# A change to a kernel

A Trainium2 kernel in Tile. Each change is traced through the code before it is run; then its result is given, and at the end why.

## The inputs

From the reference program:

~~~python
D_MODEL = 1024
BATCH = 1
SEQ = 512
DEPTH = 1
N_HEADS = 8
N_KV_HEADS = 2
HEAD_DIM = 64
GQA_GROUP = N_HEADS // N_KV_HEADS
ATTN_DIM = N_HEADS * HEAD_DIM
KV_DIM = N_KV_HEADS * HEAD_DIM
WINDOW = 128
ATTN_BLOCK = 128
ROT_DIM = HEAD_DIM // 4
ROPE_THETA = 500000.0
CONV_DIM = D_MODEL // 2
CONV_WIDTH = 3
SPLIT_SIZES = (ATTN_DIM, KV_DIM, KV_DIM, CONV_DIM, CONV_DIM, CONV_DIM, D_MODEL, D_MODEL)
PROJ_WIDTH = sum(SPLIT_SIZES)
SPLIT_POINTS = tuple(int(v) for v in np.cumsum(SPLIT_SIZES)[:-1])
N_GROUPS = 4
EXPERTS_PER_GROUP = 8
N_EXPERTS = N_GROUPS * EXPERTS_PER_GROUP
TOP_K = 2
D_FF_EXPERT = D_MODEL // 4
MOE_BLOCK = 128
NORM_EPS = 1e-6
MASK_VALUE = -1e30
DEPTH_2 = 2
GRID_W = 64
Q_BLOCK = 128
ROPE_THETA_2 = 10000.0
EPS = 1e-6
A_HEADS = 8
A_KV_HEADS = 2
B_HEADS = 8
B_Q_RANK = 384
B_KV_RANK = 256
B_NOPE = 64
B_ROPE = 32
B_V = 64
C_HEADS = 16
C_WIN_ROWS = 8
C_WIN_COLS = 16
D_FF = 4 * D_MODEL
A_Q = A_HEADS * HEAD_DIM
A_KV = A_KV_HEADS * HEAD_DIM
def setup_inputs(seed=0):
    out = dict(first_inputs(seed))
    for name, value in second_inputs(seed + 1).items():
        if name != "x":
            out[name + "_2"] = value
    return out
def setup_inputs(seed=0):
    import zlib
    import numpy as np
    out = dict(_drawn_inputs(seed))
    spreads = {}
    factors = {'q_norm_g': 7.567,
     'k_norm_g': 8.0,
     'attn_sink': 8.0,
     'b_router_group': 7.907,
     'b_router_expert': 5.142,
     'norm_mix_2': 4.155,
     'ev_a_q_norm_2': 8.0,
     'ev_a_k_norm_2': 8.0,
     'ev_b_q_norm_2': 8.0,
     'ev_b_kv_norm_2': 8.0,
     'od_rpb_2': 7.115}
    for name, (base, spread) in spreads.items():
        noise = np.random.default_rng([zlib.crc32(name.encode()), seed]).standard_normal(out[name].shape)
        drawn = base * np.exp(spread * noise) if base else spread * noise
        out[name] = __import__('jax').numpy.asarray(drawn.astype(out[name].dtype))
    for name, factor in factors.items():
        out[name] = (out[name] * factor).astype(out[name].dtype)
    return out
~~~

## The kernel

This version passes the check below. Parts that the changes do not touch are left out, as marked.

~~~python
from contextlib import ExitStack
import numpy as np
import concourse.bass as bass
import concourse.tile as tile
from concourse import mybir
F32 = mybir.dt.float32
F32R = mybir.dt.float32r
BF = mybir.dt.bfloat16
I32 = mybir.dt.int32
AF = mybir.ActivationFunctionType
OP = mybir.AluOpType
AX = mybir.AxisListType
T = 512
D = 1024
NB = 8
# ... lines 16 to 18 left out
NSPL = 4
SPL = 512
class Row:
    def __init__(self, tiles):
        self.tiles = tiles
        self.w = tiles[0].shape[1]
    def __getitem__(self, ix):
        a, b = ix[1].start, ix[1].stop
        return self.tiles[a // self.w][ix[0], a % self.w:b - a // self.w * self.w]
class Core:
    def __init__(self, ctx, tc, aps):
        self.tc, self.nc, self.a = tc, tc.nc, aps
        self.ctx = ctx
        self.const = ctx.enter_context(tc.tile_pool(name="const", bufs=1))
        self.slab = ctx.enter_context(tc.tile_pool(name="slab", bufs=1))
        self.wp = ctx.enter_context(tc.tile_pool(name="wp", bufs=1))
        self.xs = ctx.enter_context(tc.tile_pool(name="xs", bufs=1, side="right"))
        self.wr = ctx.enter_context(tc.tile_pool(name="wr", bufs=1, side="right"))
        self.tmp = ctx.enter_context(tc.tile_pool(name="tmp", bufs=1, side="right"))
        self.ps = ctx.enter_context(tc.tile_pool(name="ps", bufs=1, space=bass.MemoryType.PSUM))
# ... lines 39 to 43 left out
        self.rings = [[raw, NRAW, 0], None, None, None, None, None, None]
        self.n_split = 0
        self.cur = 0
        self.turns = 0
# ... lines 48 to 72 left out
    def _dma(self, most=None, queue=None):
        queue = queue or self.nc.sync
        while self.n_dma < (most or len(self.jobs)):
            ap, ring = self.jobs[self.n_dma]
# ... lines 77 to 93 left out
    def _split(self, upto):
        nc = self.nc
        while self.n_split < len(self.groups) and self.n_split <= upto:
            j, off, n, w, split, last = self.groups[self.n_split]
            if not split or j not in self.raw:
                break
            r = self.raw[j][:, off:off + n]
            if self.n_split in self.keep:
                h, l = self.keep[self.n_split]
            else:
                h = self.wp.tile([128, SPL], F32R, name="wh", tag="wh", bufs=NSPL)
                l = self.wp.tile([128, SPL], F32R, name="wl", tag="wl", bufs=NSPL)
            nc.scalar.copy(h[:, :n], r)
            self.spl[self.n_split] = (h, l)
            self.lows.append((self.n_split, l[:, :n], r, h[:, :n], j if last else None))
            self.n_split += 1
    def _lows(self, upto=None):
        while self.lows and (upto is None or self.lows[0][0] <= upto):
            _, l, r, h, j = self.lows.pop(0)
            self.nc.vector.tensor_sub(l, r, h)
            if j is not None:
                self._free(j)
# ... lines 116 to 141 left out
        self.rings[2] = [take, 2, 0]
# ... lines 143 to 145 left out
    def pool(self, es, name, side="left"):
        return es.enter_context(self.tc.tile_pool(name=name, bufs=1, side=side, reuse_waits="tile"))
    def bank(self, tag="acc"):
        bufs = {"acc": 2, "S": 3, "T": 2, "O": 1}[tag]
        return self.ps.tile([128, 512], F32, name="ps" + tag, tag=tag, bufs=bufs)
    def t512(self, dt=F32, tag="t", bufs=7, pool=None):
        return (pool or self.tmp).tile([128, 512], dt, name=tag, tag=tag, bufs=bufs)
    def run(self, main):
        n = 0.0
        for _ in main:
# ... lines 156 to 182 left out
    def mm3(self, acc, wh, wl, xh, xl, first, last):
        nc = self.nc
        nc.tensor.matmul(acc, wh, xh, start=first, stop=False)
        nc.tensor.matmul(acc, wh, xl, start=False, stop=False)
        nc.tensor.matmul(acc, wl, xh, start=False, stop=last)
    def block(self, nk, xh, xl, acc, first=True, last=True, x0=0, ahead=NSPL - 1):
        for k in range(nk):
            wh, wl = self.blk_w(ahead)
# ... lines 191 to 251 left out
    def norm_tokens(self, s, n=D):
        if isinstance(s, list):
            t = s[1]
            self.more_sums(s[2], t, False, True)
            m = s[0].shape[1] // 128
        else:
            t = self.bank("T")
            self.token_sums(s, self.ones[:, 0:1], 1, t, 0)
            m = 4
        return self.rstd(t[:, :m], m, n)
# ... lines 262 to 264 left out
        r = self.tmp.tile([128, 4], F32, name="rcol", tag="rcol", bufs=3)[:, :m]
# ... lines 266 to 289 left out
    def square(self, s, x, d, dve=False):
        if d == 0:
            self.nc.scalar.activation(s[0] if isinstance(s, list) else s, x, AF.Square)
            return
        q = self.t512()[:, :x.shape[1]]
        if dve:
            self.nc.vector.tensor_mul(q, x, x)
        else:
            self.nc.scalar.activation(q, x, AF.Square)
        if isinstance(s, list) and d == NB - 1:
            t = self.bank("T")
            self.more_sums(s[0], t, True, False)
            s += [t, q]
        else:
            s = s[0] if isinstance(s, list) else s
            self.nc.gpsimd.tensor_add(s, s, q)
GAINS = dict(norm1=0, norm2=8, mix0=16, mix1=24, ffn0=32, ffn1=40, final=48, q=56, k=57, aq=58, ak=59,
             bq=60, bkv=63, convw=65, convb=77, sink=81)
NGAIN = 89
def setup(c):
    nc, a = c.nc, c.a
    c.gains = c.const.tile([128, NGAIN], F32, name="gains")
# ... lines 312 to 315 left out
    c.cst = cst = c.const.tile([128, 384], F32, name="cst")
    c.ident, c.ones, c.blk = cst[:, 0:128], cst[:, 128:256], cst[:, 256:384]
# ... lines 318 to 322 left out
def ffn(c, X, H, L, s, finish, halves=False):
    nc = c.nc
    c.mark("ffn")
    with c.tc.tile_pool(name="ffn", bufs=1, reuse_waits="tile") as pool:
# ... lines 327 to 450 left out
class Heads:
    def __init__(self, c, n, cos, sin, mask):
        self.c, self.n, self.cos, self.sin, self.mask = c, n, cos, sin, mask
        self.bank = c.bank("O")
    def take(self, acc, g, b, write):
# ... lines 456 to 458 left out
        nc.scalar.activation(z, acc, AF.Copy, scale=g)
# ... lines 460 to 469 left out
        def add(t1, t2):
# ... lines 471 to 526 left out
def pairs_attn(c, units, scores, scale, pv, sink=None, lag=2, ready=None):
# ... lines 528 to 560 left out
    def sums(d, u):
# ... lines 562 to 567 left out
        d["rs"] = c.at.tile([128, 4, 2], F32, name="rs", tag="rs", bufs=2)
# ... lines 569 to 584 left out
    exps, turns, ends, end = [], [], [], None
# ... lines 586 to 636 left out
        self.c, self.V, self.vcol, self.oh, self.ol, self.room = c, V, vcol, oh, ol, room
# ... lines 638 to 681 left out
def window(c):
# ... lines 683 to 693 left out
    for d in range(NB):
        g0 = GAINS["norm1"] + d
# ... lines 696 to 700 left out
    pool2 = c.pool(es1, "win2", "right")
    qst = pool2.tile([128, 4, 2, T], F32R, name="qst")
    oh, ol = qst[:, :, 0], qst[:, :, 1]
# ... lines 704 to 748 left out
    def evac(acc, out=None):
# ... lines 750 to 752 left out
    def conv(j, x, y):
# ... lines 754 to 757 left out
        def mid():
            nc.scalar.activation(cv, u, AF.Identity, bias=G[:, GAINS["convb"] + j:GAINS["convb"] + j + 1], scale=cw(1))
# ... lines 760 to 864 left out
def load_res(c, xr, res):
    for d, t in xr.items():
        c.nc.gpsimd.dma_start(t, res(d))
    return xr
def outproj(c, mh, ml, done, start, norm, nn, early=4):
# ... lines 870 to 875 left out
        for acc in accs:
            yield from c.block(1, mh, ml, acc, first=k == 0, last=False, x0=k)
    for d in range(2, early):
# ... lines 879 to 881 left out
        yield from c.block(7, mh, ml, accs[d], last=False)
# ... lines 883 to 886 left out
    for acc in accs:
        yield from c.block(1, mh, ml, acc, first=False, x0=7)
    for d in range(NB):
        if d < early:
# ... lines 891 to 915 left out
def l0(c, nn, accs, res, norm):
    nc, a, G = c.nc, c.a, c.gains
# ... lines 918 to 920 left out
    pool2 = c.pool(es, "ev2")
    qa = pool2.tile([128, 4, 2, T], F32R, name="qa")
    ob = pool2.tile([128, 4, 2, T], F32R, name="ob")
    es1 = ExitStack()
    pool = c.pool(es1, "ev")
    c.at, c.pbufs, c.pw = pool, 3, 512
# ... lines 927 to 935 left out
    def scores_a(u, hh, i, nm, p):
# ... lines 937 to 941 left out
        nc.vector.tensor_scalar(nm, nm, st["nf"][:, i, h:h + 1], None, op0=OP.mult)
# ... lines 943 to 946 left out
    def scores_b(u, hh, i, nm, p):
# ... lines 948 to 955 left out
        nc.vector.tensor_scalar(nm, nm, st["nfb"][:, i:i + 1], None, op0=OP.mult)
        return t, T
    def latent(n, g0, tag, keep, after):
        ss = c.tmp.tile([128, T], F32, name="ss", tag="ss", bufs=1)
        for m in range(n):
            acc = c.bank()
            yield from c.block(8, H, L, acc)
            c.square(ss, acc, m)
            keep(m, acc, G[:, g0 + m:g0 + m + 1])
        def scale():
# ... lines 966 to 968 left out
            nc.vector.tensor_mul(r2, st["rcol"], st["rcol"])
            v = c.few((4,))
            nc.vector.tensor_mul(v, t[:, :4], r2)
            nc.vector.tensor_scalar(v, v, 1.0 / (128 * n), EPS, op0=OP.mult, op1=OP.add)
            o = pool.tile([128, 4], F32, name=tag)
            nc.gpsimd.tensor_mul(o, c.rsqrt(v, (4,), pool=True), st["rcol"])
# ... lines 975 to 978 left out
    def keep_kv(m, acc, g):
        zkv[m] = c.t512(tag="z", bufs=4, pool=pool)
# ... lines 981 to 994 left out
    def stats():
        st["rcol"] = c.norm_tokens(s)
    def rows():
        st["rstd"] = c.row_tile(st["rcol"])
    def keep_k(r):
        st["k"] = r
    def scales():
        f = heads.scales(st["rcol"])
        st["f"] = pool.tile([128, 4, 8], F32, name="fq")
        st["nf"] = pool.tile([128, 4, 8], F32, name="nfq")
        nc.gpsimd.tensor_scalar(st["f"], f[:, :, 2:], 0.125, None, op0=OP.mult)
        nc.gpsimd.tensor_scalar(st["nf"], f[:, :, 2:], -0.125, None, op0=OP.mult)
# ... lines 1007 to 1009 left out
    def main():
        c.ratio = 2.2
        for m in range(6):
# ... lines 1013 to 1022 left out
            elif m == 1:
                v_tokens(c, acc, VA, st["rcol"])
# ... lines 1025 to 1035 left out
        acc = c.bank()
        yield from c.block(8, H, L, acc)
        z = c.t512(tag="z", bufs=4, pool=pool)
        kb[0] = c.slab.tile([128, 4, 2, T], F32R, name="kb0", tag="H")
        kb[1] = c.slab.tile([128, 4, 2, T], F32R, name="kb1", tag="L")
        def rope_k(acc=acc, z=z):
            r, o = slice(64, 128), slice(0, 64)
            t = c.t512()
# ... lines 1044 to 1052 left out
        nc.vector.tensor_scalar(st["fb"], st["rq"], bsc, None, op0=OP.mult)
        nc.vector.tensor_scalar(st["nfb"], st["rq"], -bsc, None, op0=OP.mult)
        for m in range(4):
# ... lines 1056 to 1058 left out
            for x, k in to:
                nc.scalar.copy(k[:, 0], x)
            for x, k in to:
                c.later(1, lambda x=x, k=k: nc.vector.tensor_sub(k[:, 1], x, k[:, 0]))
        w = [c.blk_w(NSPL - 2), c.blk_w(NSPL - 2)]
        c.mark("l0 wait")
        def up(u, ahead):
            q = pool.tile([128, 2, 2, T], F32R, name="qb", tag="qb", bufs=2)
            for hh in range(2):
                acc = c.bank()
                yield from c.block(3, cq[:, 0], cq[:, 1], acc, ahead=ahead)
                z = c.t512(tag="z", bufs=4, pool=pool)
# ... lines 1071 to 1083 left out
        for i in range(4):
            acc = c.bank()
            for k in range(2):
                x = [ckv[:, part, k, i * 128:i * 128 + 128] for part in range(2)]
                wh, wl = w[k]
                nc.tensor.matmul(acc, x[0], wh, start=k == 0, stop=False)
                nc.tensor.matmul(acc, x[0], wl, start=False, stop=False)
                nc.tensor.matmul(acc, x[1], wh, start=False, stop=k == 1)
                yield
            nc.scalar.copy(VB[:, i], acc)
# ... lines 1094 to 1096 left out
        for u in range(1, 4):
            while u >= 2 and c.started < u - 1:
                yield
            yield from up(u, NSPL - 1)
        yield from outproj(c, Cat(qa[:, :, 0], ob[:, :, 0]), Cat(qa[:, :, 1], ob[:, :, 1]),
                           lambda: 4 + pv.done, lambda: after_attn(c, es, es1, res), norm, nn)
# ... lines 1103 to 1106 left out
def after_attn(c, es, es1, res):
    xr = load_res(c, {d: c.t512() for d in range(2)}, res)
    es1.close()
    t = c.pool(es, "xr").tile([128, NB - 2, T], F32, name="xr")
    xr.update(load_res(c, {d: t[:, d - 2] for d in range(2, NB)}, res))
    return c.xs.tile([128, NB, T], F32, name="x", tag="X"), xr
# ... lines 1113 to 1167 left out
def l1(c, nn, res, norm):
    nc, a, G = c.nc, c.a, c.gains
# ... lines 1170 to 1172 left out
    pool2 = c.pool(es, "od2")
    oh = pool2.tile([128, 8, T], F32R, name="oh")
    ol = pool2.tile([128, 8, T], F32R, name="ol")
    es1 = ExitStack()
    pool = c.pool(es1, "od")
    c.at, c.pbufs, c.pw = pool, 4, 256
# ... lines 1179 to 1181 left out
    for x in qs:
        for o in (0, 576, 1152):
            nc.gpsimd.tensor_sub(x[:, o:o + 64], c.ident[:, :64], c.ident[:, :64])
    msk = pool.tile([128, 32], F32, name="msk")
    nc.scalar.dma_start(msk, a["odmask"])
    V = c.xs.tile([128, 4, D], F32, name="V", tag="X")
# ... lines 1188 to 1196 left out
    def bias(h):
# ... lines 1198 to 1201 left out
        nc.gpsimd.tensor_tensor(m[:, :256].rearrange("p (c r) -> p c r", r=8), b, msk[:, :, None].to_broadcast([128, 32, 8]),
                                op=OP.add)
# ... lines 1204 to 1206 left out
    def scores(u, hh, i, nm, sm):
# ... lines 1208 to 1217 left out
        nc.vector.tensor_tensor_reduce(out=sm[:, :w], in0=p[:, :w], in1=bms[h][:, m0:m0 + w], scale=1.0,
                                       scalar=-3e38, op0=OP.add, op1=OP.max, accum_out=nm)
        nc.vector.tensor_scalar(nm, nm, -1.0, None, op0=OP.mult)
# ... lines 1221 to 1223 left out
    def main():
        load_bias(0)
        bias(0)
        for half in range(2):
            accs = [c.bank(t) for t in (("S", "S", "S", "acc"), ("acc", "T", "T", "O"))[half]]
            for k in range(8):
                wh, wl = c.blk_w()
                for i in range(4):
                    x = [y[:, k, i * 128:i * 128 + 128] for y in (H, L)]
                    nc.tensor.matmul(accs[i], x[0], wh, start=k == 0, stop=False)
                    nc.tensor.matmul(accs[i], x[0], wl, start=False, stop=False)
                    nc.tensor.matmul(accs[i], x[1], wh, start=False, stop=k == 7)
                if half == 0 and k == 2:
                    st["rcol"] = c.norm_tokens(s)
                if half == 0 and k == 5:
                    st["rstd"] = c.row_tile(st["rcol"])
            for i in range(4):
                nc.scalar.activation(V[:, i, half * 512:half * 512 + 512], accs[i], AF.Copy,
                                     scale=st["rcol"][:, i:i + 1])
        pv = GridPV(c, V, lambda u, hh: (2 * u + hh) * 64, oh, ol, room)
        c.side.append(pairs_attn(c, range(8), scores, lambda u, hh, i: 1.0, pv, ready=lambda u: u in qk))
        c.mark("l1 pairs")
        for u in range(8):
# ... lines 1247 to 1250 left out
            z = c.t512()
            nc.vector.scalar_tensor_tensor(z, acc, 0.125, st["rstd"], op0=OP.mult, op1=OP.mult)
# ... lines 1253 to 1256 left out
            z = c.t512()
# ... lines 1258 to 1261 left out
        yield from outproj(c, oh, ol, lambda: pv.done, lambda: after_attn(c, es, es1, res), norm, nn)
# ... lines 1263 to 1277 left out
    return o
def l1_constants():
    qc = np.repeat(np.arange(16), 8)[:, None]
    kc = np.arange(32)[None]
    return {"odmask": np.where((kc >= qc) & (kc < qc + 16), 0, NEG).astype(np.float32)}
NE = 32
NP = 16
CAP = 64
NI = 12
NS = 14
DROWS = 4
def moe_jobs(c):
    gs = {}
    order = moe_order()
    def piece(i, *ring):
        n = order[i]
        w = c.a["e_w"][n // 3]
        o = 2 * (n % 3)
        if len(ring) == 1:
            gs[n] = c.add_job(w[o:o + 2].rearrange("e p n -> p e n"), [(4096, 1)], split=False, ring=ring[0])
        else:
            gs[n] = sum((c.add_job(w[o + e], [(2048, 1)], split=False, ring=ring[e]) for e in range(2)), [])
    rooms = [(2,), (3,), (2,), (1,), (1,), (0, 0), (0, 4)]
    piece(0, 2)
    piece(4, 2)
    yield
    for i, ring in ((5, (1,)), (6, (1,)), (7, (0, 0)), (2, (6, 6)), (1, (5, 5)), (3, (3,)), (8, (0, 4))):
        piece(i, *ring)
    for i in range(9, len(order)):
        ring = rooms.pop(0)
        if ring == (3,) and i > order.index(3 * NS - 1):
            ring = rooms.pop(0)
        rooms.append(ring)
        piece(i, *ring)
    for n in order:
        c.groups += gs[n]
    yield
def moe_order():
    o = []
    for p in range(NP + 1):
        if p < NP:
# ... lines 1319 to 1322 left out
class Moe:
    def __init__(self, c):
# ... lines 1325 to 1327 left out
        self.turns = 0
        self.xg = {}
# ... lines 1330 to 1332 left out
        self.wr = pool.tile([128, 8, 36], F32, name="wr")
        nc.sync.dma_start(self.wr, a["w_r"])
        nc.sync.dma_start(self.rb, a["rbias"])
        nc.sync.dma_start(self.mc, a["mcst"])
        c.rings[1] = [lambda: pool.tile([128, 4096], F32, name="ew", tag="ew", bufs=2), 2, 0]
        c._dma()
        self.wh = pool.tile([128, 8, 36], F32R, name="wrh")
        self.wl = pool.tile([128, 8, 36], F32R, name="wrl")
# ... lines 1341 to 1345 left out
        self.info = pool.tile([128, 4, NP, NI], BF, name="info")
        nc.gpsimd.memset(self.info[:, :, :, 11:12], 0.0)
        self.tok = pool.tile([128, 4, 2], BF, name="tok")
        nc.gpsimd.tensor_copy(self.tok, self.mc[:, 652:660].rearrange("p (b t) -> p b t", t=2))
        self.d4, self.d8 = self.mc[:, 640:644], self.mc[:, 644:652]
        self.hrows = c.dram.tile([T, D], F32, name="hrows")
    def norm(self):
        c, nc = self.c, self.c.nc
        s = [c.tmp.tile([128, T], F32, name="ss", tag="ss", bufs=1)]
        self.lacc = c.bank("O")
        c.split(self.wr, self.wh, self.wl)
        g0 = GAINS["norm2"]
        def done(d, xd):
            h, l = c.t512(F32R), c.t512(F32R)
            if d == NB - 1:
                c.square(s, xd, d)
            c.split(xd, h, l, c.gains[:, g0 + d:g0 + d + 1])
            if d < NB - 1:
                c.square(s, xd, d)
            else:
                self.rcol = c.norm_tokens(s)
            def pe():
                c.mm3(self.lacc[:36], self.wh[:, d], self.wl[:, d], h, l, d == 0, d == NB - 1)
                if d == NB - 1:
                    self.lg = c.t512()
                    nc.scalar.copy(self.lg[:36], self.lacc[:36])
                if d < DROWS:
                    self.row(d, xd)
            c.later(4, pe)
        return None, None, s, done
    def row(self, d, xd):
        c, nc = self.c, self.c.nc
        t = c.bank("T")
        for b in range(4):
            nc.tensor.transpose(t[:, b * 128:b * 128 + 128], xd[:, b * 128:b * 128 + 128], c.ident)
        hr = c.t512()
        nc.scalar.copy(hr, t)
        nc.scalar.dma_start(self.hrows.rearrange("(b p) d -> p b d", p=128)[:, :, d * 128:d * 128 + 128],
                            hr.rearrange("p (b d) -> p b d", d=128))
    def small(self, name, *shape, dt=F32):
        return self.pool.tile([128, *shape], dt, name=name)
    def first(self, name, src, mx, desc, n):
        nc = self.c.nc
        v = self.small(name + "v", 4, n)
        nc.vector.tensor_tensor(v, src, mx[:, :, None].to_broadcast([128, 4, n]), op=OP.is_equal)
        nc.vector.tensor_mul(v, v, desc[:, None, :].to_broadcast([128, 4, n]))
        vm = self.small(name + "m", 4)
        nc.vector.tensor_reduce(vm, v, axis=AX.X, op=OP.max)
        o = self.small(name + "o", 4, n)
        nc.vector.tensor_tensor(o, v, vm[:, :, None].to_broadcast([128, 4, n]), op=OP.is_equal)
        return o
    def route(self, X):
        c, nc = self.c, self.c.nc
        rcol = self.rcol
        t = c.bank("S")
        for b in range(4):
            nc.tensor.transpose(t[:, b * 36:b * 36 + 36], self.lg[:36, b * 128:b * 128 + 128], c.ident[:36, :36])
        for d in range(DROWS, NB):
            self.row(d, X[:, d])
        LT = self.small("LT", 4, 36)
        nc.vector.tensor_mul(LT, t[:, :144].rearrange("p (b e) -> p b e", e=36),
                             rcol[:, :, None].to_broadcast([128, 4, 36]))
        nc.vector.tensor_add(LT, LT, self.rb[:, None, :].to_broadcast([128, 4, 36]))
        gl, el = LT[:, :, 0:4], LT[:, :, 4:36]
        gm = self.small("gm", 4)
        nc.vector.tensor_reduce(gm, gl, axis=AX.X, op=OP.max)
        eg = self.small("eg", 4, 4)
        nc.vector.tensor_sub(eg, gl, gm[:, :, None].to_broadcast([128, 4, 4]))
        og = self.first("og", gl, gm, self.d4, 4)
        sel = self.small("sel", 4, 32)
        ogx = og[:, :, :, None].to_broadcast([128, 4, 4, 8])
        nc.vector.tensor_mul(sel.rearrange("p b (g e) -> p b g e", e=8), el.rearrange("p b (g e) -> p b g e", e=8), ogx)
        ei = self.small("ei", 4, 8)
        nc.vector.tensor_reduce(ei, sel.rearrange("p b (g e) -> p b e g", e=8), axis=AX.X, op=OP.add)
        m1 = self.small("m1", 4)
        m2 = self.small("m2", 4)
        nc.vector.tensor_reduce(m1, ei, axis=AX.X, op=OP.max)
        o1 = self.first("o1", ei, m1, self.d8, 8)
        e2 = self.small("e2", 4, 8)
        nc.vector.scalar_tensor_tensor(e2, o1, -3e38, ei, op0=OP.mult, op1=OP.add)
        nc.vector.tensor_reduce(m2, e2, axis=AX.X, op=OP.max)
        o2 = self.first("o2", e2, m2, self.d8, 8)
        o12 = self.small("o12", 4, 8)
        nc.vector.tensor_add(o12, o1, o2)
        Ab = self.small("Ab", 4, 32, dt=BF)
# ... lines 1431 to 1438 left out
        self.pos = self.small("pos", 4, 32)
        nc.vector.scalar_tensor_tensor(self.pos, pt[:, :128].rearrange("p (b e) -> p b e", e=32), 1.0, Ab,
                                       op0=OP.add, op1=OP.mult)
        self.idc = self.small("idc", NP)
        self.idg = self.small("idg", NP, dt=I32)
        self.gate = self.small("gate", NP)
        self.rs = self.small("rs", NP)
        self.dest = self.small("dest", NP, dt=I32)
        self.eg, self.m1, self.m2, self.o1, self.o2, self.ogx, self.counts = eg, m1, m2, o1, o2, ogx, pt
    def gates(self):
        c, nc = self.c, self.c.nc
        eg, m1, m2, o1, o2, ogx, rcol, pt = self.eg, self.m1, self.m2, self.o1, self.o2, self.ogx, self.rcol, self.counts
        cm = self.small("cm", 1)
        nc.vector.tensor_reduce(cm, pt[:, 128:160], axis=AX.X, op=OP.max)
        self.most = self.small("most", 1, dt=I32)
        nc.vector.tensor_copy(self.most, cm)
        dm = self.small("dm", 4)
        nc.vector.tensor_sub(dm, m2, m1)
        nc.scalar.activation(eg, eg, AF.Exp)
        ex = self.small("ex", 4)
        nc.scalar.activation(ex, dm, AF.Exp)
        gs = self.small("gs", 4)
        nc.vector.tensor_reduce(gs, eg, axis=AX.X, op=OP.add)
        den = self.small("den", 4)
        nc.vector.tensor_scalar(den, ex, 1.0, None, op0=OP.add)
        nc.vector.tensor_mul(den, den, gs)
        g1 = self.small("g1", 4)
        g2 = self.small("g2", 4)
        nc.vector.reciprocal(g1, den)
        nc.vector.tensor_mul(g2, g1, ex)
        gv = self.small("gv", 4, 8)
        nc.vector.tensor_mul(gv, o1, g1[:, :, None].to_broadcast([128, 4, 8]))
        rk = self.small("rk", 4, 32)
        nc.gpsimd.tensor_mul(rk.rearrange("p b (g e) -> p b g e", e=8), ogx,
                             o2[:, :, None, :].to_broadcast([128, 4, 4, 8]))
        nc.gpsimd.tensor_scalar(self.info[:, :, :, 9:11], rk.rearrange("p b (n e) -> p b n e", e=2), float(T), -4096.0,
                                op0=OP.mult, op1=OP.add)
        gv2 = self.small("gv2", 4, 8)
        nc.vector.tensor_mul(gv2, o2, g2[:, :, None].to_broadcast([128, 4, 8]))
        nc.vector.tensor_add(gv, gv, gv2)
        Gf = self.small("Gf", 4, 32)
        nc.vector.tensor_mul(Gf.rearrange("p b (g e) -> p b g e", e=8), ogx,
                             gv[:, :, None, :].to_broadcast([128, 4, 4, 8]))
        r3 = self.small("r3", 4, 3, dt=BF)
        for i in range(3):
            nc.vector.tensor_copy(r3[:, :, i], rcol)
            if i < 2:
                nc.vector.tensor_sub(rcol, rcol, r3[:, :, i])
        nc.gpsimd.tensor_copy(self.info[:, :, :, 6:9], r3[:, :, None, :].to_broadcast([128, 4, NP, 3]))
        G3 = [self.info[:, :, :, i:6:3] for i in range(3)]
        Gp = Gf.rearrange("p b (n e) -> p b n e", e=2)
        nc.vector.tensor_copy(G3[0], Gp)
        nc.vector.tensor_sub(Gp, Gp, G3[0])
        nc.vector.tensor_copy(G3[1], Gp)
        nc.vector.tensor_sub(Gp, Gp, G3[1])
        nc.vector.tensor_copy(G3[2], Gp)
    def onehot(self, n, pos):
        oh = self.pool.tile([128, 4, 4, CAP], BF, name="oh", tag="oh", bufs=2)[:, :, :2 * n]
        self.c.nc.vector.tensor_tensor(oh, self.iota[:, None, None, :CAP].to_broadcast([128, 4, 2 * n, CAP]),
                                       pos[:, :, :, None].to_broadcast([128, 4, 2 * n, CAP]), op=OP.is_equal)
        return oh
    def slots(self, n, oh, idc, idg, full=False):
        c, nc = self.c, self.c.nc
        t = c.bank("T")
        self.pick(oh, t, 0, 2, [[self.tok[:, b]] * n for b in range(4)])
        si = self.pool.tile([128, 4, 2], F32, name="st", tag="st", bufs=2)[:, :n]
        nc.vector.tensor_copy(si, t[:, :2 * n].rearrange("p (a b) -> p a b", b=2))
        nc.vector.scalar_tensor_tensor(idc, si[:, :, 0], 4097.0, si[:, :, 1], op0=OP.add, op1=OP.add)
        nc.vector.tensor_scalar(idg, idc, -1.0, T - 1.0 if full else 8191.0, op0=OP.add, op1=OP.min)
    def pick(self, oh, t, o, w, cols):
        for pp in range(len(cols[0])):
            for b in range(4):
                self.c.nc.tensor.matmul(t[:, o + pp * w:o + pp * w + w],
                                        oh[:, b, 2 * pp:2 * pp + 2, :].rearrange("p e s -> p (e s)"), cols[b][pp],
                                        start=pp == 0 and b == 0, stop=b == 3, skip_group_check=True)
    def slots2(self, n, oh, info, gate, rs, idc=None, dest=None):
        c, nc = self.c, self.c.nc
        t = c.bank("T")
        self.pick(oh, t, 0, NI, [[info[:, b, pp] for pp in range(n)] for b in range(4)])
        si = self.pool.tile([128, 4, NI], F32, name="si", tag="si", bufs=2)[:, :n]
        nc.vector.tensor_copy(si, t[:, :NI * n].rearrange("p (a b) -> p a b", b=NI))
        nc.vector.tensor_reduce(gate[0:64], si[0:64, :, 0:3], axis=AX.X, op=OP.add)
        nc.vector.tensor_reduce(gate[64:128], si[64:128, :, 3:6], axis=AX.X, op=OP.add)
        nc.vector.tensor_reduce(rs, si[:, :, 6:9], axis=AX.X, op=OP.add)
        if dest is not None:
            for e, s in enumerate((slice(0, 64), slice(64, 128))):
                nc.vector.scalar_tensor_tensor(dest[s], si[s, :, 9 + e], 4095.0, idc[s], op0=OP.add, op1=OP.add)
    def gather(self, idg, p):
        if p < 2:
            self.xg[p] = self.pool2.tile([128, D], F32, name="xg%d" % p)
        xg = self.xg[p % 2]
        self.c.nc.gpsimd.indirect_dma_start(out=xg, out_offset=None, in_=self.hrows,
                                            in_offset=bass.IndirectOffsetOnAxis(ap=idg, axis=0),
                                            bounds_check=T - 1, oob_is_err=False)
        return xg
    def scatter(self, p, Y):
        self.c.nc.gpsimd.indirect_dma_start(out=self.c.yrows,
                                            out_offset=bass.IndirectOffsetOnAxis(ap=self.dest[:, p:p + 1], axis=0),
                                            in_=Y, in_offset=None, bounds_check=2 * T - 1, oob_is_err=False)
    def results(self, b, room):
        src = self.c.yrows.rearrange("(r b p) d -> b p r d", r=2, p=128)[b]
        o = 0
        for t in room.tiles:
            self.c.nc.gpsimd.dma_start(t, src[:, o // D, o % D:o % D + room.w])
            o += room.w
        return room
    def sum_results(self, room):
        for h in range(2):
            r = room[:, h * 512:h * 512 + 512]
            self.c.nc.gpsimd.tensor_add(r, r, room[:, D + h * 512:D + h * 512 + 512])
    def add_results(self, X, b, room):
        c, nc = self.c, self.c.nc
        for h in range(2):
            t = c.bank("TS"[b % 2])
            for d in range(4):
                o = h * 512 + d * 128
                nc.tensor.transpose(t[:, d * 128:d * 128 + 128], room[:, o:o + 128], c.ident)
            x = X[:, 4 * h:4 * h + 4, b * 128:b * 128 + 128]
            nc.vector.tensor_add(x, t.rearrange("p (d t) -> p d t", t=128), x)
    def turn(self, xg):
        c, nc = self.c, self.c.nc
        xt = self.pool2.tile([128, 8, 128], F32, name="xt", tag="xt", bufs=2)
        for h in range(2):
            t = c.bank("T")
            for d in range(4):
                nc.tensor.transpose(t[:, d * 128:d * 128 + 128], xg[:, (4 * h + d) * 128:(4 * h + d) * 128 + 128], c.ident)
            g = c.gains[:, GAINS["norm2"] + 4 * h:GAINS["norm2"] + 4 * h + 4]
            nc.vector.tensor_mul(xt[:, 4 * h:4 * h + 4], t.rearrange("p (d s) -> p d s", s=128),
                                 g[:, :, None].to_broadcast([128, 4, 128]))
        return xt
    def gu(self, xt, w, rs):
        c, nc = self.c, self.c.nc
        acc = c.bank("S")
        for h in range(2):
            ws = w()
            for k in range(4):
                for e in range(2):
                    nc.tensor.matmul(acc[64 * e:64 * e + 64], xt[:, 4 * h + k, 64 * e:64 * e + 64],
                                     ws[e][:, k * 512:k * 512 + 512], start=h + k == 0, stop=h == 1 and k == 3,
                                     skip_group_check=True)
        sl = c.wp.tile([128, 256], F32, name="sl", tag="wl", bufs=NSPL)
        hd = c.wp.tile([128, 256], F32, name="hd", tag="wl", bufs=NSPL)
        nc.scalar.activation(sl, acc[:, :256], AF.Silu, scale=rs)
        nc.vector.scalar_tensor_tensor(hd, acc[:, 256:], rs, sl, op0=OP.mult, op1=OP.mult)
        return hd
    def turn_hid(self, hd):
        c, nc = self.c, self.c.nc
        t = c.bank("T")
        for f in range(2):
            nc.tensor.transpose(t[:, f * 128:f * 128 + 128], hd[:, f * 128:f * 128 + 128], c.ident)
        ht = c.wp.tile([128, 2, 128], F32, name="ht", tag="wl", bufs=NSPL)
        nc.scalar.copy(ht, t[:, :256].rearrange("p (f s) -> p f s", s=128))
        return ht
    def down(self, ht, ws, gate, Y):
        c, nc = self.c, self.c.nc
        for half in range(2):
# ... lines 1595 to 1601 left out
            if len(Y) == 1:
                if half:
                    nc.vector.tensor_scalar(Y[0][:, sl], acc, gate, None, op0=OP.mult)
# ... lines 1605 to 1608 left out
            nc.vector.scalar_tensor_tensor(Y[1][:, sl], acc, gate, Y[0][:, sl], op0=OP.mult, op1=OP.subtract)
    def spread(self, p):
        C = self.c.t512(F32R)
        self.c.nc.vector.tensor_scalar(C, self.iota, self.idc[:, p:p + 1], None, op0=OP.is_equal)
        return C
    def comb(self, X, d, slots):
        c, nc = self.c, self.c.nc
        acc = c.bank("S")
        n = 0
        for Y, C in slots:
            for y in Y:
                nc.tensor.matmul(acc, y[:, d * 128:d * 128 + 128], C, start=n == 0, stop=n == 2 * len(slots) - 1)
                n += 1
        nc.vector.tensor_add(X[:, d], acc, X[:, d])
    def beyond(self, X):
        c, nc, tc = self.c, self.c.nc, self.c.tc
        most = nc.values_load(self.most[0:1, 0:1], min_val=0, max_val=T, skip_runtime_bounds_check_because="a count of tokens")
        posd = c.dram.tile([NP, 128, 8], F32, name="posd")
        infod = c.dram.tile([NP, 128, 4 * NI], BF, name="infod")
        with tc.If(most > CAP):
# ... lines 1629 to 1632 left out
            with tc.For_i(0, NP, 1) as i:
# ... lines 1634 to 1638 left out
                for r in range(1, T // CAP):
                    nc.vector.tensor_scalar(ps, ps, -float(CAP), None, op0=OP.add)
                    idc = self.pool.tile([128, 1], F32, name="bidc")
                    idg = self.pool.tile([128, 1], I32, name="bidg")
                    gate = self.pool.tile([128, 1], F32, name="bgate")
                    rs = self.pool.tile([128, 1], F32, name="brs")
                    oh = self.onehot(1, ps.rearrange("p (b e) -> p b e", e=2))
                    self.slots(1, oh, idc, idg)
                    self.slots2(1, oh, info, gate, rs)
                    ew = c.a["e_w"]
                    turned = self.turn(self.gather(idg, 2))
                    def load(n):
                        W = c.rings[1][0]()
# ... lines 1652 to 1655 left out
                    ht = self.turn_hid(self.gu(turned, lambda: ws.pop(0), rs))
                    wd = load(2)
                    Y = c.slab.tile([128, 2, D], F32R, name="by", tag="H")
                    self.down(ht, wd, gate, [Y[:, 0], Y[:, 1]])
                    C = c.slab.tile([128, T], F32R, name="bc", tag="L")
                    nc.vector.tensor_scalar(C, self.iota, idc, None, op0=OP.is_equal)
                    for d in range(NB):
                        self.comb(X, d, [([Y[:, 0], Y[:, 1]], C)])
    def early(self):
        return self.pool2.tile([128, 4096], F32, name="ey", tag="y0")
    def quarters(self):
        return Row([self.pool2.tile([128, D], F32, name="eq", tag="yq", bufs=4) for _ in range(2)])
def moe(c, X, nn, next_g):
    nc = c.nc
    c.mark("moe")
    m = c.moe
    m.pool2 = c.pool(m.es, "moe2")
    c.rings[3] = [m.early, 1, 0]
    c.rings[6] = [m.quarters, 2, 0]
    c._dma()
    m.route(X)
    ohs = {}
    def onehot(p, n=2):
        ohs[p] = n, m.onehot(n, m.pos[:, :, 2 * p:2 * p + 2 * n])
    def slots(p):
        n, oh = ohs[p]
        m.slots(n, oh, m.idc[:, p:p + n], m.idg[:, p:p + n], p < 2)
    def slots2(p):
        n, oh = ohs.pop(p)
        m.slots2(n, oh, m.info[:, :, p:p + n], m.gate[:, p:p + n], m.rs[:, p:p + n], m.idc[:, p:p + n], m.dest[:, p:p + n])
    gather = lambda p: m.gather(m.idg[:, p:p + 1], p)
    xg = {}
    for p in range(2):
        onehot(p, 1)
        slots(p)
        xg[p] = gather(p)
    m.gates()
    c.rings[4] = [lambda: Row([c.t512() for _ in range(4)]), 1, 0]
    turns = iter(("wh", "wl"))
    def halves():
        tag = next(turns)
        return Row([c.wp.tile([128, SPL], F32, name="we", tag=tag, bufs=NSPL) for _ in range(4)])
    c.rings[5] = [halves, 2, 0]
    c._dma(queue=nc.scalar)
    xt = {0: m.turn(xg.pop(0))}
    slots2(0)
    slots2(1)
    C = {}
    Y = {}
    held = []
    def w():
        release()
        j, r = c.take_raw()
        held.append(j)
        if len(c.jobs[j][0].shape) == 3:
            return [r[:, :2048], r[:, 2048:]]
        j, r2 = c.take_raw()
        held.append(j)
        return [r, r2]
    def release():
        while held:
            c._free(held.pop(0))
    comb = lambda q, d: m.comb(X, d, [(Y[q], C[q])])
    c.mark("experts")
    onehot(2)
    ht = {}
    for p in range(NP + 1):
        if p < NP:
            hd = m.gu(xt.pop(p), w, m.rs[:, p:p + 1])
            release()
        if p == 0:
            slots(2)
            slots2(2)
        if p + 2 < NP:
            xg[p + 2] = gather(p + 2)
        if p + 1 < NP and p < 1:
            xt[p + 1] = m.turn(xg.pop(p + 1))
        o = p - 1
        if o == NP - 1:
            for i in range(4):
                m.add_results(X, i, res[i])
            for d in range(NB):
                comb(o - 1, d)
        if o >= 0:
            tile = lambda dt: m.pool2.tile([128, D], dt, name="y", tag="yq", bufs=4)
            if o < NS:
                Y[o] = (tile(F32),)
            else:
                Y[o] = (tile(F32R), tile(F32R))
            ws = w()
            m.down(ht.pop(o), ws, m.gate[:, o:o + 1], Y[o])
            release()
            if o < NS:
                m.scatter(o, Y[o][0])
            else:
                C[o] = m.spread(o)
            if o == NS - 1:
                y = m.pool2.tile([128, 4, D], F32, name="y4", tag="y0")
                res = [Row([c.wp.tile([128, SPL], F32, name="yr", tag="wh", bufs=NSPL) for _ in range(4)]),
                       Row([tile(F32), tile(F32)]), Row([y[:, 0], y[:, 1]]), Row([y[:, 2], y[:, 3]])]
                for i in range(4):
                    m.results(i, res[i])
                for r in res:
                    m.sum_results(r)
        if 1 <= p < NP - 1:
            xt[p + 1] = m.turn(xg.pop(p + 1))
        if p < NP:
            ht[p] = m.turn_hid(hd)
        if 1 <= p < 7:
            slots(2 * p + 2)
            slots2(2 * p + 2)
        if p < 6:
            onehot(2 * p + 4)
# ... lines 1769 to 1772 left out
    c._split(c.cur + 1)
    c._lows()
    for d in range(NB + 2):
        if d < NB:
            comb(NP - 1, d)
        if 1 <= d <= NB:
            nn[3](d - 1, X[:, d - 1])
            nc.sync.dma_start(c.xdr[:, d - 1], X[:, d - 1])
        if d >= 2:
            for acc in accs:
                for _ in c.block(1, *nn[:2], acc, first=d == 2, last=d == NB + 1, x0=d - 2):
# ... lines 1784 to 1786 left out
def lay_moe(i):
    o = {}
    wr = np.concatenate([i["w_router_group"][0], i["w_router_expert"][0]], axis=1)
    o["w_r"] = wr.reshape(8, 128, 36).transpose(1, 0, 2)
    o["rbias"] = np.broadcast_to(np.concatenate([i["b_router_group"][0], i["b_router_expert"][0]]), (128, 36))
    gu = np.concatenate([i["w_gate_e"][0], i["w_up_e"][0]], axis=2)
    gu = gu.reshape(NP, 2, 2, 4, 128, 512).transpose(0, 2, 1, 4, 3, 5).reshape(NP, 4, 128, 2048)
    dn = i["w_down_e"][0].reshape(NP, 2, 2, 128, 1024).transpose(0, 1, 3, 2, 4).reshape(NP, 2, 128, 2048)
    o["e_w"] = np.concatenate([gu, dn], axis=1)
# ... lines 1796 to 1816 left out
def lay_out(w, early=4):
    b = w.reshape(8, 128, 8, 128).transpose(2, 0, 1, 3)
    order = [(d, k) for k in range(7) for d in range(2)] + [(d, k) for d in range(2, early) for k in range(7)]
    order += [(d, 7) for d in range(early)] + [(d, k) for d in range(early, 8) for k in range(8)]
# ... lines 1821 to 1851 left out
def constants():
    o = {}
    p = np.arange(128)
    cst = np.zeros((128, 384), np.float32)
    cst[:, :128] = np.eye(128)
    cst[:, 128:256] = 1
    cst[:, 256:384] = (p[:, None] // 64) == (p[None] // 64)
    o["cst"] = cst
# ... lines 1860 to 1869 left out
def layout(i):
    i = {k: np.asarray(v) for k, v in i.items()}
    o = {"gains": lay_gains(i)}
# ... lines 1873 to 1878 left out
def body(ctx, tc, a):
# ... lines 1880 to 1884 left out
    next(mj)
# ... lines 1886 to 1890 left out
    c.yrows = c.dram.tile([2 * T, D], F32, name="yrows")
    c.xdr = c.dram.tile([128, NB, T], F32, name="xdr")
    c.xdr2 = c.dram.tile([128, NB, T], F32, name="xdr2")
# ... lines 1894 to 1904 left out
    ffn(c, X, *nn, final(c, X, a["out"]), halves=True)
def kernel(**inputs):
# ... lines 1907 to 1911 left out
    a["out"] = nc.dram_tensor("out", (128, NB, T), F32, kind="ExternalOutput").ap()
# ... lines 1913 to 1915 left out
    o = r.results[0]["out"].transpose(1, 0, 2).reshape(D, 64, 8)
    return np.ascontiguousarray(o.transpose(2, 1, 0).reshape(1, T, D))
~~~

## The check

Each version is built for the chip and then run in the instruction-level simulator with its race detector on. The run must end, and the outputs must be finite and agree with the reference within bounds. A version can fail by a data race, a semaphore race, a deadlock, NaN or inf, wrong values, a read of memory that it has not written, or a refusal by the build. The simulator fills memory that was never written with NaN and refuses most reads of bytes that still belong to an earlier tile. Tile gives a tile its slot at its first write; tiles of one tag take their slots in the order in which the code first writes them, while other ready work may be reordered; a deadlock over slots is found when the kernel is built.

## Change 1, to the kernel above

~~~diff
--- before.py
+++ after.py
@@ -1743,6 +1743,9 @@
             else:
                 Y[o] = (tile(F32R), tile(F32R))
             ws = w()
+            if o == NP - 1:
+                c._split(c.cur + 1)
+                c._lows()
             m.down(ht.pop(o), ws, m.gate[:, o:o + 1], Y[o])
             release()
             if o < NS:
@@ -1755,8 +1758,6 @@
                        Row([tile(F32), tile(F32)]), Row([y[:, 0], y[:, 1]]), Row([y[:, 2], y[:, 3]])]
                 for i in range(4):
                     m.results(i, res[i])
-                for r in res:
-                    m.sum_results(r)
         if 1 <= p < NP - 1:
             xt[p + 1] = m.turn(xg.pop(p + 1))
         if p < NP:
~~~

### Trace

1. The diff, in order.
 - Hunk 1: inside `if o >= 0:`, after `ws = w()` and before `m.down(...)`, the trip with `o == NP - 1` (p = 16) now calls `c._split(c.cur + 1)` and `c._lows()`. It touches pool `wp`, tags "wh" and "wl" (4 slots each), the ring bookkeeping, ScalarE copies and VectorE subtracts.
 - Hunk 2: at `o == NS - 1` (o = 13, p = 14), `for r in res: m.sum_results(r)` is removed. It touches the four `res` rows: tags "wh", "yq" and "y0", on GpSimd.

2. Hunk 1, the wh slots. Can a split tile be held up by `res[0]`? `res[0]` takes four [128, 512] "wh" tiles at p = 14. At p = 16 `add_results(X, 0, res[0])` stands above the new lines, and its transposes are the last readers of the first two of those tiles. The first split `h` then waits only on result DMAs and transposes already written into the program. The transposes depend on the result DMAs, not on `down`, so no cycle forms here.

3. Hunk 1, the wl slots. `ht[15]` was written by `turn_hid` at p = 15 and is read by `down` after the new lines. `sl` and `hd` of p = 15 have had their last readers. The loop `while ... self.n_split <= upto` with `upto = cur + 1` makes groups up to `cur + 1`. If `cur` is the next group to take, that is two `l` tiles. Live "wl" is then 1 + 2 = 3 of 4. The lines of `take_raw` that move `cur` are left out. `_split` also breaks when `j not in self.raw`, so it skips pieces that are not yet issued. After the loop the old call repeats, and `n_split` keeps a group from being done twice.

4. Hunk 1, the ring. Can `_free(j)` in `_lows` hand out room that `down` still reads? The jobs behind `ws` stay in `held` until `release()` after `down`, while `_lows` frees only the `j` of a split group. The body of `_free` is left out, but different jobs are freed. The operands are legal: ScalarE copies SBUF to SBUF, and VectorE subtracts in SBUF. The early work changes timing only, on the printed lines.

5. Hunk 2, who writes the rows. `gates` sets `info[..., 9:11]` to `rk * 512 - 4096`, with `rk = ogx * o2`. For the first choice `dest = idc - 4096 + 4095`, the token's own row 0..511. For the second choice 512 is added, giving rows 512..1023. So `scatter` puts a token's best expert in `yrows[t]` and its second expert in `yrows[512 + t]`, for all pairs o = 0..13.

6. Hunk 2, who reads them. `results(b, room)` views `(r b p) d -> b p r d` with r = 2 and loads 2048 columns per partition: columns 0..1023 hold r = 0 and columns 1024..2047 hold r = 1. For `res[0]`, tiles 0 and 1 hold r = 0 and tiles 2 and 3 hold r = 1. For `res[1]` to `res[3]`, tile 0 holds r = 0 and tile 1 holds r = 1.

7. Hunk 2, the addition. Does anything else fold r = 1 in? `sum_results` was `r += room[:, D + h*512 : ...]`, for h = 0 and 1. `add_results` uses `o = h*512 + d*128`: h = 0, d = 0 gives 0; h = 0, d = 3 gives 384; h = 1, d = 3 gives 896. Columns reach 1023 at most, so none of them comes from r = 1. The other contribution to X is `comb`, for pairs 14 and 15 only (`Y[o]` with o >= NS). The unchanged left-out lines worked beside a complete sum before, so they do not supply this term.

8. Removing the sum leaves ordering intact: the transposes now depend directly on the DMAs that write r = 0. The r = 1 tiles are written and never read, and in `res[0]` and `res[1]` their slots can be reused once the DMA ends. Finite values flow: r = 0 rows are read exactly as before.

9. Size of the error. Each token whose second expert lies in 0..27 loses `gate2 * expert2(x)`, where `g2 = g1 * ex` and `ex = exp(m2 - m1)`. That term is nonzero for every token, up to equal weight with the first. It hits most of the 512 tokens, and `xdr`, the second layer and `out` carry it on. The bounds are not printed, which leaves a little room.

10. Weighing. The early split may shift timing, but it closes on slots and on `held`. The missing second-expert sum is certain on every schedule and raises no build or race complaint. The forecast is finite output that disagrees with the reference.

Verdict before the run: it gives wrong values (chance of passing: 3 in 100).

### Result

The version deadlocked.

~~~text
DeadlockException: Deadlock detected!
Tile sl_4612 (needed by I-4522, BassTileConditionalBlock from kernel.py::1628) is waiting for a slot of tag 'wl' of pool 'wp' (bufs=4); only 2 of that tag's slots are held (by wl_4490, wl_4493), but this control-flow block can't start until as many are free as its body uses.
If the tiles on a line above must be live at the same time, raise bufs= for their tag or give some of them another tag.
  line 1914, in kernel: with tile.TileContext(nc) as tc, ExitStack() as ctx:
~~~

## Why change 1 failed

Another version passed the same check. Against the failing version (the hunks that bear on the fault; 11 others are left out):

~~~diff
--- before.py
+++ after.py
@@ -1743,9 +1748,6 @@
             else:
                 Y[o] = (tile(F32R), tile(F32R))
             ws = w()
-            if o == NP - 1:
-                c._split(c.cur + 1)
-                c._lows()
             m.down(ht.pop(o), ws, m.gate[:, o:o + 1], Y[o])
             release()
             if o < NS:
@@ -1758,6 +1760,8 @@
                        Row([tile(F32), tile(F32)]), Row([y[:, 0], y[:, 1]]), Row([y[:, 2], y[:, 3]])]
                 for i in range(4):
                     m.results(i, res[i])
+                for r in res:
+                    m.sum_results(r)
         if 1 <= p < NP - 1:
             xt[p + 1] = m.turn(xg.pop(p + 1))
         if p < NP:
~~~

The message names `sl`, tag "wl" of pool "wp", needed by the conditional block that `with tc.If(most > CAP):` in `beyond` opens. That body calls `self.turn_hid(self.gu(...))`. `gu` makes `sl` and `hd`, and `turn_hid` makes `ht`, all with `tag="wl", bufs=NSPL`, and NSPL = 4. These printed lines make 3 tiles in each of the 7 trips of `for r in range(1, T // CAP)`, more in all than the tag's 4 slots.

The added `c._split(c.cur + 1)` runs at `o == NP - 1` and creates low halves under the same tag. The message lists two holders, `wl_4490` and `wl_4493`, so 4 - 2 = 2 slots are free, fewer than the body uses. The rule comes from the message: a control-flow block "can't start until as many are free as its body uses".

The readers of those two tiles are the `c.block(1, *nn[:2], acc, ...)` matmuls of the closing loop. They use `X` after `nn[3](d - 1, X[:, d - 1])`, and `beyond` may add to `X` through `comb`, so they stand behind the block. The block waits for the slots and the slots wait for work behind the block.

The repair deletes the three added lines. The remaining `c._split(c.cur + 1)` stands after the expert loop, likely behind the call of `beyond`. This cures the cycle, because no split weight is then held across the block.

On a chip. The build stops while the instructions are being ordered, so no program exists and nothing reaches a chip.

The trace in hindsight. Step 3 is where it went wrong. It counted `ht[15]` plus two `l` tiles as "3 of 4" and stopped at `down`. The count is fair for that moment, and after `down` it leaves exactly the two holders in the message. It was assumed without a check that nothing between `down` and the readers of those tiles needs "wl" slots. No step visited `beyond`. Its printed `self.turn_hid(self.gu(turned, lambda: ws.pop(0), rs))` needs `sl`, `hd` and `ht` inside one `tc.If`, and even for one trip of its loop 2 + 3 = 5 exceeds 4. Since the block updates `X`, it has to precede the closing loop that reads `X`. Steps 4 and 10 then wrongly reduced the early split to a matter of timing.

Steps 5 to 9 name a second fault, the lost `sum_results`. On the printed lines it stands, since `add_results` reads only columns 0 to 1023. Step 7 is false in one detail: it names `comb` for pairs 14 and 15 as the only other contribution to `X`, while `beyond` also calls `comb`, for the slots past `CAP` of every pair. That does not supply the rows that `scatter` wrote for the second choices. No run shows it (not run), because the build stops first. The passing version restores the call.

To carry over. When a tile's first write is moved earlier past a `tc.If` block, count the slots of its tag that stay held until readers behind the block, and add every slot of that tag that the block's body uses, helper calls included.
